# A change to a kernel

A Trainium2 kernel in Tile for eight cores. Each change is traced through the code before it is run; then its result is given, and at the end why.

## The inputs

From the reference program:

~~~python
D_MODEL = 2048
BATCH = 1
SEQ = 512
DEPTH = 1
CHUNK = 64
Q_BLOCK = 2 * CHUNK
MIX_WIDTH = D_MODEL
ATTN_WIDTH = MIX_WIDTH // 2
ATTN_HEADS = 8
ATTN_HEAD_DIM = ATTN_WIDTH // ATTN_HEADS
LRU_WIDTH = MIX_WIDTH - ATTN_WIDTH
LRU_BLOCKS = 8
LRU_BLOCK_DIM = LRU_WIDTH // LRU_BLOCKS
CONV_WIDTH = 4
LRU_C = 8.0
OFF_Q = 0
OFF_K = OFF_Q + ATTN_WIDTH
OFF_V = OFF_K + ATTN_WIDTH
OFF_F = OFF_V + ATTN_WIDTH
OFF_LX = OFF_F + ATTN_HEADS
OFF_LY = OFF_LX + LRU_WIDTH
IN_COLS = OFF_LY + LRU_WIDTH
PEER_HEADS = 8
PEER_N_KEYS = 128
PEER_N_EXPERTS = PEER_N_KEYS * PEER_N_KEYS
PEER_QUERY_DIM = 256
PEER_HALF = PEER_QUERY_DIM // 2
PEER_TOPK = 16
PEER_TOKEN_BLOCK = 128
N_ADA = 6
EPS = 1e-6
kernel_name = 'hymba_fox_rglru_peer_adaln'
_drawn_inputs = setup_float32
def setup_float32(seed: int = 0) -> dict:
    key = jax.random.key(0)
    ks = jax.random.split(key, 26)
    f32 = jnp.float32
    L, D = DEPTH, D_MODEL
    def nrm(k, shape, scale):
        return jax.random.normal(k, shape, f32) * scale
    a0 = jax.random.uniform(ks[12], (L, LRU_WIDTH), f32, 0.9, 0.999) ** (1.0 / LRU_C)
    return {
        'x': nrm(ks[0], (BATCH, SEQ, D), 1.0),
        'c': nrm(ks[1], (BATCH, D), 1.0),
        'w_ada': nrm(ks[2], (L, D, N_ADA * D), 0.5 * D ** -0.5),
        'b_ada': nrm(ks[3], (L, N_ADA * D), 0.01),
        'g_mix': 1.0 + nrm(ks[4], (L, D), 0.05),
        'w_in': nrm(ks[5], (L, D, IN_COLS), D ** -0.5),
        'b_f': jax.random.uniform(ks[6], (L, ATTN_HEADS), f32, 1.0, 4.0),
        'conv_w': nrm(ks[7], (L, CONV_WIDTH, LRU_WIDTH), CONV_WIDTH ** -0.5),
        'conv_b': nrm(ks[8], (L, LRU_WIDTH), 0.01),
        'lru_w_a': nrm(ks[9], (L, LRU_BLOCKS, LRU_BLOCK_DIM, LRU_BLOCK_DIM), LRU_BLOCK_DIM ** -0.5),
        'lru_b_a': nrm(ks[10], (L, LRU_WIDTH), 0.01),
        'lru_w_x': nrm(ks[11], (L, LRU_BLOCKS, LRU_BLOCK_DIM, LRU_BLOCK_DIM), LRU_BLOCK_DIM ** -0.5),
        'lru_b_x': nrm(ks[13], (L, LRU_WIDTH), 0.01),
        'lru_lambda': jnp.log(a0) - jnp.log1p(-a0),
        'g_attn_out': 1.0 + nrm(ks[14], (L, ATTN_WIDTH), 0.05),
        'g_lru_out': 1.0 + nrm(ks[15], (L, LRU_WIDTH), 0.05),
        'w_out': nrm(ks[16], (L, MIX_WIDTH, D), MIX_WIDTH ** -0.5),
        'g_ffn': 1.0 + nrm(ks[17], (L, D), 0.05),
        'peer_w_q': nrm(ks[18], (L, D, PEER_HEADS * PEER_QUERY_DIM), D ** -0.5),
        'peer_k1': nrm(ks[19], (L, PEER_HEADS, PEER_N_KEYS, PEER_HALF), PEER_HALF ** -0.5),
        'peer_k2': nrm(ks[20], (L, PEER_HEADS, PEER_N_KEYS, PEER_HALF), PEER_HALF ** -0.5),
        'peer_u': nrm(ks[21], (L, PEER_N_EXPERTS, D), D ** -0.5),
        'peer_v': nrm(ks[22], (L, PEER_N_EXPERTS, D), 1.0),
        'g_final': 1.0 + nrm(ks[23], (D,), 0.05),
    }
def setup_float32(seed=0):
    import zlib
    import numpy as np
    out = dict(_drawn_inputs(seed))
    spreads = {}
    factors = {'conv_b': 3.893,
     'lru_b_a': 39.652,
     'lru_b_x': 8.0,
     'g_attn_out': 2.847,
     'g_lru_out': 2.672}
    for name, (base, spread) in spreads.items():
        noise = np.random.default_rng([zlib.crc32(name.encode()), seed]).standard_normal(out[name].shape)
        drawn = base * np.exp(spread * noise) if base else spread * noise
        out[name] = __import__('jax').numpy.asarray(drawn.astype(out[name].dtype))
    for name, factor in factors.items():
        out[name] = (out[name] * factor).astype(out[name].dtype)
    return out
def setup_inputs():
    return {k: jnp.asarray(v).astype(jnp.bfloat16) for k, v in setup_float32(0).items()}
~~~

## The kernel

This version passes the check below. Parts that the changes do not touch are left out, as marked.

~~~python
import numpy as np
import concourse.bass as bass
import concourse.tile as tile
from concourse import mybir
F32 = mybir.dt.float32
BF = mybir.dt.bfloat16
U32 = mybir.dt.uint32
ALU = mybir.AluOpType
ACT = mybir.ActivationFunctionType
AX = mybir.AxisListType
GROUPS = [list(range(8))]
A8 = ("core_a", "core_b", "hbm")
EPS = 1e-6
# ... lines 14 to 53 left out
def kernel(tc, ins, outs):
    nc = tc.nc
    x, c, w_ada, b_ada = ins["x"], ins["c"], ins["w_ada"], ins["b_ada"]
    out = outs[0]
    V, S, G, P = nc.vector, nc.scalar, nc.gpsimd, nc.tensor
    pid = nc.partition_id()
# ... lines 60 to 63 left out
    with ExitStack() as es:
        cp = es.enter_context(tc.sbuf_pool(name="const", bufs=1))
        blk = es.enter_context(tc.sbuf_pool(name="blk", bufs=13))
        big = es.enter_context(tc.sbuf_pool(name="big", bufs=1))
        es2 = ExitStack()
        wk = es2.enter_context(tc.sbuf_pool(name="wk", bufs=2))
        tf = es2.enter_context(tc.sbuf_pool(name="tf", bufs=11))
        th = es2.enter_context(tc.sbuf_pool(name="th", bufs=11))
        ps = es.enter_context(tc.psum_pool(name="ps", bufs=8))
        def bank(shape=(128, 512), dt=F32):
            t = ps.tile(list(shape), dt, tag="b", name="pb")
            return t
        def blkt(shape, dt=BF):
            return blk.tile(shape, dt, tag="blk", name="blk")
        cf = cp.tile([128, 512], F32, name="cf")
        cb = cp.tile([128, 576], BF, name="cb")
# ... lines 80 to 85 stand in the diff
        onesb, trib, allb = cb[:, 288:320], cb[:, 320:448], cb[:, 448:576]
        wada_v = w_ada[0, :, :].rearrange("(k p) (j d) -> p k j d", p=128, j=6)
        def load_ada(j):
            t0 = blkt([128, 8, 256])
            t1 = blkt([128, 8, 256])
            for h, t in ((0, t0), (1, t1)):
                nc.sync.dma_start(out=t[:], in_=wada_v[:, 8 * h:8 * h + 8, j, bass.ds(pid * 256, 256)])
            return t0, t1
        def load_x(i):
            t = blkt([128, 2048])
            nc.sync.dma_start(out=t[:], in_=x[0, 128 * i:128 * i + 128, :])
            xt.append(t)
        xt = []
        ada = {}
# ... lines 100 to 111 stand in the diff
        win = big.tile([128, 16, 641], BF, name="win", tag="S1")
        w_in = ins["w_in"][0, :, :].rearrange("(k p) n -> p k n", p=128)
        def load_win(o, d, n):
            nc.sync.dma_start(out=win[:, :, d:d + n], in_=w_in[:, :, bass.ds(pid * n + o, n)])
        load_win(3080, 256, 128)
        def colload(name, src, n=1):
            t = cp.tile([128, n], BF, name=name + "_b")
            with nc.allow_non_contiguous_dma("small"):
                nc.sync.dma_start(out=t[:], in_=src)
            f = cp.tile([128, n], F32, name=name)
            G.tensor_copy(f[:], t[:])
            return f
        def vec(n):
            return ins[n][0, :].rearrange("(p o) -> p o", o=1)
        lam = colload("lam", vec("lru_lambda"))
        cw = colload("cw", ins["conv_w"][0, :, :].rearrange("i c -> c i"), 4)
# ... lines 128 to 130 left out
        lwa = cp.tile([128, 128], BF, name="lwa")
        nc.sync.dma_start(out=lwa[:], in_=ins["lru_w_a"][0, 0, :, :])
        lwx = cp.tile([128, 128], BF, name="lwx")
        nc.sync.dma_start(out=lwx[:], in_=ins["lru_w_x"][0, 0, :, :])
# ... lines 135 to 138 left out
        bf8 = cp.tile([1, 1], BF, name="bf8")
        nc.sync.dma_start(out=bf8[:], in_=ins["b_f"][0:1, bass.ds(pid, 1)])
        bf8f = cp.tile([1, 1], F32, name="bf8f")
        G.tensor_copy(bf8f[:], bf8[:])
        load_win(0, 0, 128)
        load_win(1024, 128, 128)
        gat = colload("gat", vec("g_attn_out"))
# ... lines 146 to 152 stand in the diff
            src = ins["peer_u"][0, 128 * e:128 * e + 128, :]
            if e in PEU:
                nc.sync.dma_start(out=R[:, e % 4, :], in_=src)
                return
            for a in range(4):
                nc.sync.dma_start(out=R[32 * a:32 * a + 32, e % 4, :].rearrange("p (g f) -> p g f", g=4),
                                  in_=src[:, 512 * a:512 * a + 512].rearrange("(g i) f -> i g f", g=4))
# ... lines 160 to 163 left out
        def permute(e, q):
            S.copy(block(e)[:, 4 * q:4 * q + 4, :].rearrange("p m (r j) -> p m r j", r=8),
                   R[:, e % 4, :].rearrange("p (r m j) -> p m r j", r=8, m=16)[:, 4 * q:4 * q + 4])
            if q == 3:
                load_u(e + 4)
        def transpose_q(e, q):
            pb = bank([128, 512], BF)
            for k in range(4):
                P.transpose(pb[:, 128 * k:128 * k + 128], uT[e][:, 4 * q + k, :], identb)
            S.copy(uT[e][:, 4 * q:4 * q + 4, :].rearrange("p k e -> p (k e)"), pb[:])
        def transpose_u(e):
            for q in range(4):
                permute(e, q)
                if q:
                    transpose_q(e, q - 1)
            transpose_q(e, 3)
        fills = [(e, g) for e in range(16) if e not in PEU for g in range(4)]
        def fill(n):
            for _ in range(n):
                e, g = fills.pop(0)
                V.transpose(block(e)[:, :, 32 * g:32 * g + 32],
# ... lines 185 to 192 stand in the diff
        for h in range(2):
            nc.sync.dma_start(out=wo[h][:], in_=ins["w_out"][0, :, :].rearrange("(k p) n -> p k n", p=128)[:, 8 * h:8 * h + 8, :])
        for e in range(4):
            load_u(e)
        xs = big.tile([128, 4, 256], BF, name="xs")
        nc.sync.dma_start(out=xs[:], in_=x[0, :, :].rearrange("(i p) d -> p i d", p=128)[:, :, bass.ds(pid * 256, 256)])
        wq = [R[:, 4 + h, :].rearrange("p (k n) -> p k n", k=8) for h in range(2)]
        for h in range(2):
            for r in range(8):
                nc.sync.dma_start(out=wq[h][16 * r:16 * r + 16], in_=ins["peer_w_q"][0, :, :].rearrange("(r m j) n -> r j m n", r=8, m=16)[r, :, 8 * h:8 * h + 8, :])
        kks = cp.tile([128, 2, 128], BF, name="kks")
        nc.sync.dma_start(out=kks[:, 0, :], in_=ins["peer_k1"][0, 0, :, :])
        nc.sync.dma_start(out=kks[:, 1, :], in_=ins["peer_k2"][0, 0, :, :])
        selt = cp.tile([128, 4, 64], BF, name="selt")
        nc.sync.dma_start(out=selt[:], in_=band_d[bass.ds(448 - pid * 64, 512), :].rearrange("(i p) t -> p i t", p=128))
        gfr = cp.tile([128, 512], BF, name="gfr")
        for q in range(4):
            nc.sync.dma_start(out=gfr[32 * q:32 * q + 32, :], in_=ins["g_final"][512 * q:512 * q + 512].rearrange("(o f) -> o f", o=1).to_broadcast([32, 512]))
        ms = tc.manual_schedule(engines={mybir.EngineType.PE, mybir.EngineType.Activation, mybir.EngineType.DVE})
        ms.__enter__()
        eps_c = cp.tile([128, 1], F32, name="eps_c")
        V.memset(eps_c[:], EPS)
        def rsqrt_mean(dst, src, n):
            S.activation(dst, src, ACT.Ln, scale=1.0 / n, bias=eps_c[:])
            S.activation(dst, dst, ACT.Exp, scale=-0.5)
# ... lines 218 to 222 left out
        def spread(out, hl, i, rhs, start=True, stop=True):
            for b in range(2):
                P.matmul(out, lhsT=hl[:, b, i:i + 1].to_broadcast([128, 128]), rhs=rhs,
                         start=start and b == 0, stop=stop and b == 1)
        def allgather(dst, src, pat="R p f -> S p R f"):
            with tc.collective(replica_groups=GROUPS, shared_outs=[dst], sems=1) as cc:
                (rc,) = cc.sems
                inc = cc.remote_dma_broadcast_einops(dst, src, remote_sem=rc, repeat=pat)
                cc.wait_inc(rc, inc, acquire=[dst])
        def alltoall(dst, src, pat):
            with tc.collective(replica_groups=GROUPS, shared_outs=[dst], sems=1) as cc:
                (rc,) = cc.sems
                inc = cc.remote_dma_broadcast_einops(dst, src, remote_sem=rc, rearrange=pat)
# ... lines 236 to 241 stand in the diff
        V.tensor_copy(scf[:], pc0[:])
        S.activation(sct[:], scf[:], ACT.Tanh, scale=0.5)
        V.tensor_scalar(sct[:], sct[:], 1.0, 0.5, ALU.add, ALU.mult)
        V.tensor_mul(scb[:], sct[:], scf[:])
        S.preload_act_table_set("natural_log_exp_and_others")
        def mod_mm(j):
            pm = bank([1, 256])
# ... lines 249 to 282 stand in the diff
                for k in range(8):
# ... lines 284 to 303 stand in the diff
        S.activation(sp[:, 0:1], sp[:, 0:1], ACT.Ln, bias=1.0)
        V.tensor_scalar(sp[:, 1:2], lam[:], -1.0, 0.0, ALU.mult, ALU.max)
        V.tensor_add(sp[:, 0:1], sp[:, 0:1], sp[:, 1:2])
        V.tensor_scalar(sp[:, 2:3], sp[:, 0:1], 4.0, None, ALU.mult)
        V.tensor_scalar(sp[:, 3:4], sp[:, 0:1], -4.0, None, ALU.mult)
        hb = cp.tile([128, 2], F32, name="hb")
        V.tensor_scalar(hb[:, 0:1], lba[:], 0.5, None, ALU.mult)
        V.tensor_scalar(hb[:, 1:2], lbx[:], 0.5, None, ALU.mult)
        def proj(d):
            pb = bank()
            for k in range(16):
                P.matmul(pb[:], lhsT=win[:, k, d:d + 128], rhs=ht[k], start=(k == 0), stop=(k == 15))
# ... lines 316 to 320 left out
        msg = big.tile([128, 2, 520], BF, name="msg")
# ... lines 322 to 324 left out
        V.tensor_scalar(xc[:], lx[:], cw[:, 3:4], cbv[:], ALU.mult, ALU.add)
        for s in range(1, 4):
            V.scalar_tensor_tensor(xc[:, s:512], lx[:, 0:512 - s], cw[:, 3 - s:4 - s], xc[:, s:512], ALU.mult, ALU.add)
# ... lines 328 to 331 left out
        pr_ = bank()
        P.matmul(pr_[:], lhsT=lwa[:], rhs=xcb[:], start=True, stop=True)
        pi_ = bank()
        P.matmul(pi_[:], lhsT=lwx[:], rhs=xcb[:], start=True, stop=True)
        thr, thi, tz = ftile("thr"), ftile("thi"), ftile("tz")
        S.activation(thr[:], pr_[:], ACT.Tanh, scale=0.5, bias=hb[:, 0:1])
        S.activation(tz[:], thr[:], ACT.Tanh, scale=sp[:, 2:3], bias=sp[:, 2:3])
        S.activation(thi[:], pi_[:], ACT.Tanh, scale=0.5, bias=hb[:, 1:2])
        S.preload_act_table_set("natural_log_exp_and_others")
        aa = ftile("aa")
        S.activation(aa[:], thr[:], ACT.Exp, scale=sp[:, 3:4], bias=sp[:, 3:4])
        V.scalar_tensor_tensor(thi[:], thi[:], 1.0, xc[:], ALU.add, ALU.mult)
        V.tensor_mul(thr[:], aa[:], aa[:])
        V.scalar_tensor_tensor(tz[:], thr[:], 1.0, tz[:], ALU.add, ALU.mult)
        V.tensor_scalar(tz[:], tz[:], 1e-30, None, ALU.max)
        S.activation(tz[:], tz[:], ACT.Ln)
        S.activation(tz[:], tz[:], ACT.Exp, scale=0.5)
        bfb = bank([128, 1])
        P.matmul(bfb[:], lhsT=onesf[0:1, :], rhs=bf8f[:], start=True, stop=True)
        bfc = cp.tile([128, 1], F32, name="bfc")
        V.tensor_copy(bfc[:], bfb[:])
        vn = th.tile([128, 4, 128], BF, name="vn", tag="h")
        fc = wk.tile([128, 4], F32, name="fc", bufs=1)
        for i in range(4):
            pb = bank([128, 129])
            for k in range(16):
                P.matmul(pb[:], lhsT=htt[:, k, 128 * i:128 * i + 128], rhs=win[:, k, 512:641], start=(k == 0), stop=(k == 15))
            S.copy(vn[:, i, :], pb[:, 0:128])
            V.tensor_scalar(fc[:, i:i + 1], pb[:, 128:129], bfc[:], None, ALU.add)
# ... lines 361 to 368 left out
        nls = wk.tile([128, 3], F32, name="nls", bufs=1)
# ... lines 370 to 374 left out
        V.scalar_tensor_tensor(tz[:], tz[:], 0.5, thi[:], ALU.mult, ALU.mult)
        hh = ftile("hh")
        V.tensor_tensor_scan(hh[:], aa[:], tz[:], 0.0, ALU.mult, ALU.add)
        V.tensor_mul(hh[:], hh[:], gl[:])
        sql = htile("sql")
        V.tensor_scalar(msg[:, :, 256:512], hh[:].rearrange("p (u t) -> p u t", u=2), glr[:], None, ALU.mult)
# ... lines 381 to 383 left out
        S.activation(sql[:], hh[:], ACT.Square)
        pcum = bank()
# ... lines 386 to 397 left out
        for i in range(4):
            n = 128 * (i + 1)
            pb = bank()
            P.matmul(pb[:, 0:n], lhsT=qT[:, 128 * i:n], rhs=kT[:, 0:n], start=True, stop=True)
            pl.append(pb)
        prb = []
        def softmax_a(i):
# ... lines 405 to 410 left out
            mx = wk.tile([128, 4], F32, name="mx", bufs=4)
            V.reduce_max(mx[:, 0:1], lg[:, 0:n], axis=AX.X)
            V.tensor_scalar(mx[:, 1:2], mx[:, 0:1], -1.0, None, ALU.mult)
            pr = ftile("pr")
            S.activation(pr[:, 0:n], lg[:, 0:n], ACT.Exp, bias=mx[:, 1:2], accum_out=mx[:, 2:3])
            return pr, mx
        def softmax_b(i, pr, mx):
            n = 128 * (i + 1)
            V.reciprocal(mx[:, 3:4], mx[:, 2:3])
            p = htile("prb")
            V.tensor_scalar(p[:, 0:n], pr[:, 0:n], mx[:, 3:4], None, ALU.mult)
            pt = bank([128, 512], BF)
            for j in range(i + 1):
# ... lines 424 to 430 stand in the diff
            for i in (2 * u, 2 * u + 1):
                for j in range(i + 1):
                    P.matmul(po[:, 128 * (i % 2):128 * (i % 2) + 128], lhsT=vn[:, j, :], rhs=PT[j][:, 128 * i:128 * i + 128],
                             start=(j == 0), stop=(j == i))
            V.tensor_scalar(msg[:, u, 0:256], po[:], gat[:], None, ALU.mult)
            sqa = th.tile([128, 256], BF, name="sqa", tag="h")
            S.activation(sqa[:], po[:], ACT.Square)
            pst = bank([128, 4])
            for i in range(2):
                P.matmul(pst[:, 2 + i:3 + i], lhsT=sql[:, 256 * u + 128 * i:256 * u + 128 * i + 128], rhs=onesb[:, 0:1], start=True, stop=True)
            for i in range(2):
                P.matmul(pst[:, i:i + 1], lhsT=sqa[:, 128 * i:128 * i + 128], rhs=onesb[:, 0:1], start=True, stop=True)
# ... lines 443 to 453 stand in the diff
        s2 = softmax_a(2)
# ... lines 455 to 471 stand in the diff
            for i in range(4):
                P.transpose(pb[:, 128 * i:128 * i + 128], xs[:, i, 128 * h:128 * h + 128], identb)
            S.copy(xsT[:, h, :], pb[:])
# ... lines 475 to 481 stand in the diff
        sqx = wk.tile([128, 2, 512], BF, name="sqx", bufs=1)
        zr = big.tile([128, 2, 16, 258], BF, name="zr", tag="S2")
        g2 = cp.tile([8, 256], F32, name="g2")
        def halves(ap):
            return ap.rearrange("p (a t) -> p a t", a=2)
        def wout_stats(u):
            st = wk.tile([128, 4], F32, name="st")
            V.tensor_reduce(st[:], mrg[:, u, :, 512:520].rearrange("p r (t s) -> p s r t", t=2), axis=AX.XY, op=ALU.add)
            rsm = wk.tile([128, 4], F32, name="rsm")
            rsqrt_mean(rsm[:], st[:], 1024)
            return rsm
        def wout_hilo(rsm):
            return hilo(rsm[:], 4, "rsh")
        def wout_mm(u, h):
            pp = bank([128, 2, 256])
            for a in range(2):
                for r in range(8):
                    P.matmul(pp[:, a, :], lhsT=wo[a][:, r, 128 * h:128 * h + 128], rhs=mrg[:, u, r, 256 * a:256 * a + 256],
                             start=(r == 0), stop=(r == 7))
            return pp
        def wout_scale(u, rsh):
            pb = bank([128, 4, 128])
            for i in range(4):
                spread(pb[:, i, :], rsh, i, identb)
            S.copy(mid[:, 2 + u, :], pb[:].rearrange("p a t -> p (a t)"))
        def wout_post(u, h, pp):
            rsb = halves(mid[:, 2 + u, :])
            x1T = halves(mid[:, u, :])
            t = halves(mid[:, 4 + h, :])
            V.scalar_tensor_tensor(t, pp[:], gcol[:, h:h + 1], rsb, ALU.mult, ALU.mult)
            V.tensor_add(t[:, 0, :], t[:, 0, :], xsT[:, h, 256 * u:256 * u + 256])
            V.tensor_add(x1T[:, h, :], t[:, 0, :], t[:, 1, :])
            S.activation(sqx[:, h, 256 * u:256 * u + 256], x1T[:, h, :], ACT.Square)
            V.tensor_scalar(msg2[:, u, h, 0:256], x1T[:, h, :], gcol[:, 2 + h:3 + h], None, ALU.mult)
        def wout_sums(u):
            ps2 = bank([128, 2])
            for i in range(2):
                for h in range(2):
                    P.matmul(ps2[:, i:i + 1], lhsT=sqx[:, h, 256 * u + 128 * i:256 * u + 128 * i + 128], rhs=onesb[:, 0:1],
# ... lines 521 to 523 left out
        def wout_tail(u, post):
            n = 257 if u == 0 else 256
            with tc.collective(replica_groups=GROUPS, shared_outs=[zst[:, u], zr[:, u]], sems=2) as cc:
                ra, rb = cc.sems
                inc = 0
                for h in range(2):
                    if h:
                        post()
                        wout_sums(u)
                        ia = cc.remote_dma_broadcast_einops(zst[:, u], mst[:, u], remote_sem=ra, repeat="R p f -> S p R f")
                    for a in range(8):
                        inc += cc.remote_dma_broadcast_einops(zr[:, u, 8 * h + a, 0:n], msg2[16 * a:16 * a + 16, u, h, 0:n],
# ... lines 536 to 568 stand in the diff
        kkT = cp.tile([128, 2, 128], BF, name="kkT")
        pkk = bank([128, 2, 128], BF)
        for h in range(2):
            P.transpose(pkk[:, h, :], kks[:, h, :], identb)
        S.copy(kkT[:], pkk[:])
        gbias = cp.tile([128, 16], F32, name="gbias")
        qbias = cp.tile([128, 2], F32, name="qbias")
        rs2b = wk.tile([128, 2, 256], BF, name="rs2b", bufs=1)
        def x1_rows(u):
            for i in range(2):
                pb = bank([128, 256])
                for h in range(2):
                    P.transpose(pb[:, 128 * h:128 * h + 128], mid[:, u, 256 * h + 128 * i:256 * h + 128 * i + 128], identf)
# ... lines 582 to 584 left out
        qq = wk.tile([128, 2, 512], BF, name="qq", bufs=1)
        scs = []
        def h2_stats(u):
            st2 = wk.tile([128, 2], F32, name="st2")
            V.tensor_reduce(st2[:], zst[:, u].rearrange("p r (t s) -> p s r t", t=2), axis=AX.XY, op=ALU.add)
            rs2 = wk.tile([128, 2], F32, name="rs2")
            rsqrt_mean(rs2[:], st2[:], 2048)
# ... lines 592 to 594 left out
        def h2_scale(u, rs2h):
            prs = bank([128, 256])
            for i in range(2):
                spread(prs[:, 128 * i:128 * i + 128], rs2h, i, identb)
            S.copy(rs2b[:, u, :], prs[:])
        def h2_apply(u):
            for g in range(4):
                zg = zr[:, u, 4 * g:4 * g + 4, 0:256]
                V.tensor_tensor(zg, zg, rs2b[:, u, :].unsqueeze(1).to_broadcast([128, 4, 256]), ALU.mult)
        def queries_mm(u, hook=None):
            n = 257 - u
            pq = [bank([128, n]) for _ in range(2)]
            for k in range(16):
                for h in range(2):
                    P.matmul(pq[h][:], lhsT=wq[k // 8][:, k % 8, 128 * h:128 * h + 128], rhs=h2v(k, u), start=(k == 0), stop=(k == 15))
# ... lines 610 to 612 left out
        def queries_out(u, pq):
            for h in range(2):
                if u == 0:
                    V.tensor_copy(qbias[:, h:h + 1], pq[h][:, 256:257])
                V.tensor_scalar(qq[:, h, 256 * u:256 * u + 256], pq[h][:, 0:256], qbias[:, h:h + 1], None, ALU.add)
        def keys(u):
            for i in (2 * u, 2 * u + 1):
                pb = bank([128, 2, 128])
                for h in range(2):
                    P.matmul(pb[:, h, :], lhsT=qq[:, h, 128 * i:128 * i + 128], rhs=kkT[:, h, :], start=True, stop=True)
                sc = wk.tile([128, 2, 128], F32, name="sc", bufs=4)
                S.copy(sc[:], pb[:])
                scs.append(sc)
        gta = big.tile([128, 16, 512], BF, name="gta", tag="S3")
        def score_mm(e, u):
            pb = bank([128, 257 - u])
            for k in range(16):
                P.matmul(pb[:], lhsT=uT[e][:, k, :], rhs=h2v(k, u), start=(k == 0), stop=(k == 15))
            return pb
        def score_act(e, u, pb):
            if u == 0:
                S.copy(gbias[:, e:e + 1], pb[:, 256:257])
            S.activation(gta[:, e, 256 * u:256 * u + 256], pb[:, 0:256], ACT.Gelu_apprx_tanh, bias=gbias[:, e:e + 1])
        def score(e, u):
            score_act(e, u, score_mm(e, u))
        iotai = iotab[:, 0:16]
        v16 = wk.tile([128, 4, 2, 16], F32, name="v16", bufs=1)
        i16 = wk.tile([128, 4, 2, 16], U32, name="i16", bufs=1)
        vs = wk.tile([128, 4, 16], F32, name="vs", bufs=1)
        ic = wk.tile([128, 4, 16], U32, name="ic", bufs=1)
        info = wk.tile([128, 3, 64], BF, name="info", bufs=1)
        nms = wk.tile([128, 4, 4], F32, name="nms", bufs=1)
# ... lines 645 to 657 stand in the diff
            cdf = cd[:].rearrange("p a b -> p (a b)")
            tc2 = wk.tile([128, 256], F32, name="tc2", bufs=1)
            V.max(vs[:, i, 0:8], cdf)
            V.max_index(ic[:, i, 0:8], vs[:, i, 0:8], cdf)
            V.match_replace(tc2[:], vs[:, i, 0:8], cdf, -3.0e38)
            V.max(vs[:, i, 8:16], tc2[:])
            V.max_index(ic[:, i, 8:16], vs[:, i, 8:16], tc2[:])
            V.tensor_scalar(nms[:, i, 0:1], vs[:, i, 0:1], -1.0, None, ALU.mult)
            ifl = wk.tile([128, 2, 16], BF, name="ifl")
            V.tensor_copy(ifl[:], i16[:, i])
            au = wk.tile([128, 2, 16], U32, name="au")
            V.tensor_scalar(au[:, 0, :], ic[:, i, :], 4, None, ALU.logical_shift_right)
            V.tensor_scalar(au[:, 1, :], ic[:, i, :], 15, None, ALU.bitwise_and)
            af = wk.tile([128, 2, 16], BF, name="af")
            V.tensor_copy(af[:], au[:])
            oh = wk.tile([128, 2, 16, 16], BF, name="oh")
            for h in range(2):
                for k8 in range(2):
                    V.tensor_tensor(oh[:, h, :, 8 * k8:8 * k8 + 8], iotae[:, 0:16, :],
                                    af[:, h, 8 * k8:8 * k8 + 8].unsqueeze(1).to_broadcast([128, 16, 8]), ALU.is_equal)
            ohs[i] = oh
            (G if i else V).tensor_tensor(oh[:], oh[:], ifl[:].unsqueeze(3).to_broadcast([128, 2, 16, 16]), ALU.mult)
        def topk_b(i):
            sf = wk.tile([128, 2, 16], F32, name="sf")
            V.tensor_reduce(sf[:], ohs[i][:].rearrange("p h a k -> p h k a"), axis=AX.X, op=ALU.add)
            V.tensor_copy(info[:, 0:2, 16 * i:16 * i + 16], sf[:])
        def topk_softmax():
            ew = wk.tile([128, 4, 16], F32, name="ew", bufs=1)
            for i in range(4):
                S.activation(ew[:, i, :], vs[:, i, :], ACT.Exp, bias=nms[:, i, 0:1], accum_out=nms[:, i, 1:2])
            V.reciprocal(nms[:, :, 2:3], nms[:, :, 1:2])
            V.tensor_tensor(info[:, 2, :].rearrange("p (i k) -> p i k", i=4), ew[:], nms[:, :, 2:3].to_broadcast([128, 4, 16]), ALU.mult)
        iotae = wk.tile([128, 128, 8], BF, name="iotae", bufs=1)
        x1r = wk.tile([128, 4, 256], BF, name="x1r", bufs=1)
        r0 = h2_stats(0)
# ... lines 693 to 699 stand in the diff
        fill(1)
        r1 = h2_hilo(r1)
        pq0 = queries_mm(0, lambda: h2_scale(1, r1))
        h2_apply(1)
        queries_out(0, pq0)
        pb0 = score_mm(0, 0)
        keys(0)
# ... lines 707 to 713 stand in the diff
        x1_rows(0)
        x1_rows(1)
        with tc.collective(replica_groups=GROUPS, shared_outs=[x1r[:], g2[:]], sems=2) as cc:
            ra, rg = cc.sems
            ia = cc.remote_dma_broadcast_einops(x1r[:].rearrange("p i f -> p (i f)"), x1n[:].rearrange("p i f -> p (i f)"),
                                                remote_sem=ra, rearrange="R (S p) f -> S (R p) f")
            ig = cc.remote_dma_broadcast_einops(g2[:], m2[:], remote_sem=rg, repeat="R p f -> S (R p) f")
            cc.wait_inc(ra, ia, acquire=[x1r[:]])
            cc.wait_inc(rg, ig, acquire=[g2[:]])
        W1 = big.tile([128, 10240], BF, name="W1", tag="S1")
# ... lines 724 to 727 left out
        ga2h = cp.tile([8, 256], BF, name="ga2h")
        G.tensor_copy(ga2h[:], g2[:])
        ga2b = big.tile([128, 2048], BF, name="ga2b")
        def ga2_bcast():
            for q in range(4):
                pb = bank()
                for h in range(2):
                    P.matmul(pb[:, 256 * h:256 * h + 256], lhsT=identb[0:8, 2 * q + h:2 * q + h + 1].to_broadcast([8, 128]), rhs=ga2h[:], start=True, stop=True)
                S.copy(ga2b[:, 512 * q:512 * q + 512], pb[:])
        inr = big.tile([128, 8, 192], BF, name="inr")
        def send_info():
            allgather(inr[:], info[:].rearrange("p a b -> p (a b)"))
        tT = []
        wsend = W1[:, 0:8192].rearrange("p (i t) -> p i t", t=64)
        inq = big.tile([128, 12, 8, 16], BF, name="inq")
        def own_tokens():
            V.tensor_copy(inq[:], inr[:].rearrange("p r (a k) -> p a r k", k=16))
            for a in range(3):
                pb = bank([128, 64])
# ... lines 747 to 800 stand in the diff
        for e0, e1 in ((0, 12), (12, 16)):
            for r in range(8):
                gs = gta[:, e0:e1, 64 * r:64 * r + 64]
                V.tensor_tensor(gs, gs, wrc[:, r, e0:e1, :], ALU.mult)
        vt = []
        for e in range(16):
            if e < 13:
                t = blkt([128, 2048])[:]
            elif e < 15:
                t = R[:, e - 9, :]
            else:
                t = wk.tile([128, 2048], BF, name="v15", bufs=1)[:]
            nc.sync.dma_start(out=t, in_=ins["peer_v"][0, 128 * e:128 * e + 128, :])
            vt.append(t)
        pcr = W1[:, 0:8192].rearrange("p (u f) -> p u f", u=4)
        def expert_out(i, w, hook=None):
            py = [bank() for _ in range(2)]
# ... lines 818 to 822 left out
            def mm(e, q):
                P.matmul(py[q][:], lhsT=gta[:, e, 128 * i:128 * i + 128], rhs=vt[e][:, c0 + 512 * q:c0 + 512 * q + 512],
                         start=(e == 0), stop=(e == 15))
            def send(a, b):
                alltoall(pcr[:, 2 + i % 2, a:b], pcr[:, i % 2, a:b], "R (S p) f -> S (R p) f")
# ... lines 828 to 845 left out
        def finish_a(i):
            ry = pcr[:, 2 + i % 2, :]
            pf = bank()
            for q in range(4):
                P.matmul(pf[32 * q:32 * q + 32, :], lhsT=sela, rhs=ry[:, 512 * q:512 * q + 512], start=True, stop=True,
                         tile_position=(0, 32 * q))
            xx = wk.tile([128, 512], F32, name="xx", bufs=1)
            jk = wk.tile([128, 512], BF, name="jk", bufs=1)
# ... lines 854 to 891 left out
~~~

## The check

Each version is built for the chip and then run in the instruction-level simulator with its race detector on. The run must end, and the outputs must be finite and agree with the reference within bounds. A version can fail by a data race, a semaphore race, a deadlock, NaN or inf, wrong values, a read of memory that it has not written, or a refusal by the build. The simulator fills memory that was never written with NaN and refuses most reads of bytes that still belong to an earlier tile. Tile gives a tile its slot at its first write; tiles of one tag take their slots in the order in which the code first writes them, while other ready work may be reordered; a deadlock over slots is found when the kernel is built. The race detector takes semaphore waits and drains, with what follows from them, as order. Queue order serves between TensorE's matmuls and transposes, except in the row-tile case below; on another engine it does not order a compute instruction's write after an earlier compute instruction's read, whatever the distance. It also counts as data races, when nothing orders them, two engines on one PSUM bank and 32-partition quadrant, reads included; two matmuls from different row tiles of one tiling mode into one bank and quadrant; and two Pool instructions in which different Q7 cores both read or both write the same 16 partitions, the cores being counted from each operand's start partition. A wait on an engine's compute instruction covers its earlier compute instructions. Most reads of SBUF or PSUM bytes last written under another tensor's name are refused, padding included.

## Change 1, to the kernel above

~~~diff
--- before.py
+++ after.py
@@ -80,6 +80,11 @@
         c_r = cp.tile([16, 128], BF, name="c_r")
         nc.sync.dma_start(out=c_r[:], in_=c[0, :].rearrange("(k p) -> k p", p=128))
         nc.sync.dma_start(out=cb[:], in_=cb_d[:, :])
+        vr = cp.tile([16, 128], BF, name="vr")
+        nc.sync.dma_start(out=vr[0:12, :].rearrange("(j h) p -> j h p", j=6),
+                          in_=b_ada[0, :].rearrange("(j d) -> j d", j=6)[:, bass.ds(pid * 256, 256)].rearrange("j (h p) -> j h p", h=2))
+        for n, name in ((12, "g_mix"), (14, "g_ffn")):
+            nc.sync.dma_start(out=vr[n:n + 2, :], in_=ins[name][0, bass.ds(pid * 256, 256)].rearrange("(h p) -> h p", h=2))
         identf, onesf = cf[:, 0:128], cf[:, 128:256]
         maskf, bsf = cf[:, 256:384], cf[:, 384:512]
         identb, iotab, sela = cb[:, 0:128], cb[:, 128:256], cb[:, 256:288]
@@ -100,12 +105,8 @@
         ada[1] = load_ada(1)
         load_x(0)
         ada[0] = load_ada(0)
-        brow = cp.tile([1, 6, 256], BF, name="brow")
-        nc.sync.dma_start(
-            out=brow[:],
-            in_=b_ada[0:1, :].rearrange("o (j d) -> o j d", j=6)[:, :, bass.ds(pid * 256, 256)])
-        gmixr = cp.tile([1, 256], BF, name="gmixr")
-        nc.sync.dma_start(out=gmixr[:], in_=ins["g_mix"][0:1, bass.ds(pid * 256, 256)])
+        brow = cp.tile([1, 256], BF, name="brow")
+        nc.sync.dma_start(out=brow[:], in_=b_ada[0:1, bass.ds(pid * 256 + 5 * 2048, 256)])
         for i in range(1, 4):
             load_x(i)
         nc.sync.dma_start(out=cf[:], in_=cf_d[:, :])
@@ -146,7 +147,7 @@
         glr = colload("glr", vec("g_lru_out"))
         R = big.tile([128, 6, 2048], BF, name="R")
         uT = {}
-        PEU = (1, 5, 7, 8)
+        PEU = (1, 4, 5, 6, 7)
         def load_u(e):
             if e >= 16:
                 return
@@ -185,8 +186,6 @@
                             R[:, e % 4, 512 * g:512 * g + 512].rearrange("p (r m j) -> p m r j", r=2, m=16))
                 if g == 3:
                     load_u(e + 4)
-        gffnr = cp.tile([1, 256], BF, name="gffnr")
-        nc.sync.dma_start(out=gffnr[:], in_=ins["g_ffn"][0:1, bass.ds(pid * 256, 256)])
         for j in (2, 4, 3, 5):
             ada[j] = load_ada(j)
         wo = [blkt([128, 8, 256]) for _ in range(2)]
@@ -236,6 +235,9 @@
                 cc.wait_inc(rc, inc, acquire=[dst])
         pc0 = bank([128, 16], BF)
         P.transpose(pc0[:], c_r[:], identb[0:16, 0:16])
+        pvr = bank([128, 16], BF)
+        P.transpose(pvr[:], vr[:], identb[0:16, 0:16])
+        bcol = cp.tile([128, 16], F32, name="bcol")
         scf = cp.tile([128, 16], F32, name="scf")
         sct = cp.tile([128, 16], F32, name="sct")
         scb = cp.tile([128, 16], BF, name="scb")
@@ -249,34 +251,38 @@
             for k in range(16):
                 P.matmul(pm[:], lhsT=scb[:, k:k + 1], rhs=ada[j][k // 8][:, k % 8, :], start=(k == 0), stop=(k == 15))
             return pm
+        def mod_col(j):
+            pm = bank([128, 2])
+            for h in range(2):
+                for k in range(16):
+                    P.matmul(pm[:, h:h + 1], lhsT=ada[j][k // 8][:, k % 8, 128 * h:128 * h + 128], rhs=scb[:, k:k + 1],
+                             start=(k == 0), stop=(k == 15))
+            return pm
+        def mod_shift(dst, pm, j):
+            V.tensor_tensor(dst, pm[:], bcol[:, 2 * j:2 * j + 2], ALU.add)
         def mod_scale(dst, pm, j, g):
-            r = wk.tile([1, 256], F32, name="modrow")
-            V.tensor_tensor(r[:], pm[:], brow[:, j, :], ALU.add)
-            V.scalar_tensor_tensor(dst, r[:], 1.0, g, ALU.add, ALU.mult)
-        def to_cols(g, j, name):
-            pb = bank([128, 2, 8])
-            for h in range(2):
-                P.matmul(pb[:, h, :], lhsT=g[:, 256 * j + 128 * h:256 * j + 128 * h + 128], rhs=identf[0:8, 0:8],
-                         start=True, stop=True)
-            t = cp.tile([128, 16], F32, name=name)
-            V.tensor_copy(t[:].rearrange("p (r h) -> p h r", h=2), pb[:])
-            return t
-        m1 = cp.tile([1, 512], F32, name="m1")
-        mod_scale(m1[:, 0:256], mod_mm(1), 1, gmixr[:])
-        pm0 = mod_mm(0)
-        V.tensor_tensor(m1[:, 256:512], pm0[:], brow[:, 0, :], ALU.add)
-        g1 = cp.tile([8, 512], F32, name="g1")
-        allgather(g1[:], m1[:], "R p f -> S (R p) f")
-        ssx = cp.tile([128, 4], F32, name="ssx")
+            mod_shift(dst, pm, j)
+            V.scalar_tensor_tensor(dst, dst, 1.0, bcol[:, g:g + 2], ALU.add, ALU.mult)
+        m1 = cp.tile([128, 4], F32, name="m1")
+        V.tensor_copy(bcol[:], pvr[:])
+        mod_scale(m1[:, 0:2], mod_col(1), 1, 12)
+        mod_shift(m1[:, 2:4], mod_col(0), 0)
+        g1 = cp.tile([128, 8, 4], F32, name="g1")
+        allgather(g1[:], m1[:])
+        ssx = cp.tile([128, 4, 2], F32, name="ssx")
         rsx = cp.tile([128, 4], F32, name="rsx")
         htt = big.tile([128, 16, 512], BF, name="htt", tag="S2")
         ht = [htt[:, k, :] for k in range(16)]
         def x_stat(i):
             junk = big.tile([128, 2048], BF, name="junk", tag="S3")
-            r = rsx[:, i:i + 1]
-            S.activation(junk[:], xt[i][:], ACT.Square, accum_out=ssx[:, i:i + 1])
-            rsqrt_mean(r, ssx[:, i:i + 1], 2048)
-            V.tensor_scalar(xt[i][:], xt[i][:], r, None, ALU.mult)
+            r, c = rsx[:, i:i + 1], 1408
+            S.activation(junk[:, 0:c], xt[i][:, 0:c], ACT.Square, accum_out=ssx[:, i, 0:1])
+            V.scalar_tensor_tensor(junk[:, c:], xt[i][:, c:], 1.0, xt[i][:, c:], ALU.mult, ALU.mult, accum_out=ssx[:, i, 1:2])
+            V.tensor_scalar(ssx[:, i, 1:2], ssx[:, i, 1:2], 1.0 / 2048, EPS, ALU.mult, ALU.add)
+            S.activation(r, ssx[:, i, 0:1], ACT.Ln, scale=1.0 / 2048, bias=ssx[:, i, 1:2])
+            S.activation(r, r, ACT.Exp, scale=-0.5)
+        def x_scale(i):
+            V.tensor_scalar(xt[i][:], xt[i][:], rsx[:, i:i + 1], None, ALU.mult)
         def x_tr(i, engines):
             for h in range(2):
                 pb = bank([128, 8, 128], BF)
@@ -284,20 +290,23 @@
                     P.transpose(pb[:, k, :], xt[i][:, 1024 * h + 128 * k:1024 * h + 128 * k + 128], identb)
                 (V.tensor_copy if engines[h] == "V" else S.copy)(htt[:, 8 * h:8 * h + 8, 128 * i:128 * i + 128], pb[:])
         x_stat(0)
+        x_scale(0)
         x_stat(1)
+        x_scale(1)
         x_tr(0, "VV")
         x_stat(2)
-        x_tr(1, "VV")
+        x_scale(2)
+        x_tr(1, "VA")
         x_stat(3)
         x_tr(2, "AV")
-        G1 = to_cols(g1, 0, "G1c")
-        sh1 = to_cols(g1, 1, "sh1c")
+        x_scale(3)
         x_tr(3, "AV")
         for k in range(16):
+            ga, gb = g1[:, k // 2, k % 2:k % 2 + 1], g1[:, k // 2, 2 + k % 2:3 + k % 2]
             if k % 3 == 2:
-                S.activation(ht[k], ht[k], ACT.Identity, scale=G1[:, k:k + 1], bias=sh1[:, k:k + 1])
+                S.activation(ht[k], ht[k], ACT.Identity, scale=ga, bias=gb)
             else:
-                V.tensor_scalar(ht[k], ht[k], G1[:, k:k + 1], sh1[:, k:k + 1], ALU.mult, ALU.add)
+                V.tensor_scalar(ht[k], ht[k], ga, gb, ALU.mult, ALU.add)
         sp = cp.tile([128, 4], F32, name="sp")
         S.activation(sp[:, 0:1], lam[:], ACT.Abs)
         S.activation(sp[:, 0:1], sp[:, 0:1], ACT.Exp, scale=-1.0)
@@ -424,7 +433,6 @@
                 P.transpose(pt[:, 128 * j:128 * j + 128], p[:, 128 * j:128 * j + 128], identb)
             for j in range(i + 1):
                 S.copy(PT[j][:, 128 * i:128 * i + 128], pt[:, 128 * j:128 * j + 128])
-        mga = cp.tile([1, 768], F32, name="mga")
         mrg = big.tile([128, 2, 8, 520], BF, name="mrg", tag="S3")
         def merge(u):
             po = bank([128, 256])
@@ -443,11 +451,12 @@
             V.tensor_copy(msg[:, u, 512:516], pst[:])
             V.tensor_sub(msg[:, u, 516:520], pst[:], msg[:, u, 512:516])
             allgather(mrg[:, u], msg[:, u])
+        msg2 = big.tile([128, 2, 2, 258], BF, name="msg2")
         m2 = cp.tile([1, 256], F32, name="m2")
         gcol = cp.tile([128, 6], F32, name="gcol")
         s0 = softmax_a(0)
         s1 = softmax_a(1)
-        pm2 = mod_mm(2)
+        pm2 = mod_col(2)
         softmax_b(0, *s0)
         softmax_b(1, *s1)
         merge(0)
@@ -455,17 +464,18 @@
         permute(1, 0)
         permute(1, 1)
         s3 = softmax_a(3)
+        mod_shift(gcol[:, 0:2], pm2, 2)
         fill(1)
-        pm4 = mod_mm(4)
+        pm4 = mod_col(4)
         transpose_q(1, 0)
         transpose_q(1, 1)
-        pm3 = mod_mm(3)
         softmax_b(2, *s2)
-        V.tensor_tensor(mga[:, 0:256], pm2[:], brow[:, 2, :], ALU.add)
+        pm3 = mod_col(3)
         softmax_b(3, *s3)
-        mod_scale(mga[:, 256:512], pm4, 4, gffnr[:])
+        mod_scale(gcol[:, 2:4], pm4, 4, 14)
+        mod_shift(gcol[:, 4:6], pm3, 3)
         merge(1)
-        V.tensor_tensor(mga[:, 512:768], pm3[:], brow[:, 3, :], ALU.add)
+        V.tensor_copy(msg2[:, 0, :, 256:257], gcol[:, 4:6].unsqueeze(2))
         xsT = big.tile([128, 2, 512], BF, name="xsT")
         for h in range(2):
             pb = bank([128, 512], BF)
@@ -475,7 +485,6 @@
         es2.close()
         wk = es.enter_context(tc.sbuf_pool(name="wk2", bufs=2, reuse_waits="tile"))
         mid = big.tile([128, 10, 512], F32, name="mid", tag="S1")
-        msg2 = big.tile([128, 2, 2, 258], BF, name="msg2")
         mst = wk.tile([128, 2, 4], BF, name="mst", bufs=1)
         zst = wk.tile([128, 2, 8, 4], BF, name="zst", bufs=1)
         x1n = big.tile([128, 4, 256], BF, name="x1n")
@@ -536,33 +545,25 @@
                                                               remote_sem=rb, repeat="R p f -> S (R p) f")
                 cc.wait_inc(ra, ia, acquire=[zst[:, u]])
                 cc.wait_inc(rb, inc, acquire=[zr[:, u]])
-        def mod_cols(a, b):
-            pgc = bank([128, 6])
-            for j in range(a, b):
-                P.matmul(pgc[:, j:j + 1], lhsT=mga[:, 128 * j:128 * j + 128], rhs=onesf[0:1, 0:1], start=True, stop=True)
-            V.tensor_copy(gcol[:, a:b], pgc[:, a:b])
         rs0 = wout_stats(0)
-        fill(1)
+        ppa = wout_mm(0, 0)
         rsh0 = wout_hilo(rs0)
-        mod_cols(0, 6)
-        V.tensor_copy(msg2[:, 0, :, 256:257], gcol[:, 4:6].unsqueeze(2))
-        ppa = wout_mm(0, 0)
         wout_scale(0, rsh0)
         ppb = wout_mm(0, 1)
         fill(2)
         wout_post(0, 0, ppa)
+        wout_tail(0, lambda: wout_post(0, 1, ppb))
+        rs1 = wout_stats(1)
+        ppa = wout_mm(1, 0)
+        fill(1)
+        rsh1 = wout_hilo(rs1)
+        wout_scale(1, rsh1)
+        ppb = wout_mm(1, 1)
         permute(1, 2)
         permute(1, 3)
         transpose_q(1, 2)
         transpose_q(1, 3)
-        wout_tail(0, lambda: wout_post(0, 1, ppb))
-        rs1 = wout_stats(1)
         fill(1)
-        rsh1 = wout_hilo(rs1)
-        ppa = wout_mm(1, 0)
-        wout_scale(1, rsh1)
-        ppb = wout_mm(1, 1)
-        fill(2)
         wout_post(1, 0, ppa)
         pm5 = mod_mm(5)
         wout_tail(1, lambda: wout_post(1, 1, ppb))
@@ -645,13 +646,14 @@
         ohs = {}
         def topk_a(i):
             sc = scs[i]
-            for h in range(2):
-                tm = wk.tile([128, 128], F32, name="tm", bufs=1)
-                V.max(v16[:, i, h, 0:8], sc[:, h, :])
-                V.max_index(i16[:, i, h, 0:8], v16[:, i, h, 0:8], sc[:, h, :])
-                V.match_replace(tm[:], v16[:, i, h, 0:8], sc[:, h, :], -3.0e38)
-                V.max(v16[:, i, h, 8:16], tm[:])
-                V.max_index(i16[:, i, h, 8:16], v16[:, i, h, 8:16], tm[:])
+            tm = wk.tile([128, 2, 128], F32, name="tm", bufs=1)
+            for f in (lambda h: V.max(v16[:, i, h, 0:8], sc[:, h, :]),
+                      lambda h: V.max_index(i16[:, i, h, 0:8], v16[:, i, h, 0:8], sc[:, h, :]),
+                      lambda h: V.match_replace(tm[:, h, :], v16[:, i, h, 0:8], sc[:, h, :], -3.0e38),
+                      lambda h: V.max(v16[:, i, h, 8:16], tm[:, h, :]),
+                      lambda h: V.max_index(i16[:, i, h, 8:16], v16[:, i, h, 8:16], tm[:, h, :])):
+                for h in range(2):
+                    f(h)
             cd = wk.tile([128, 16, 16], F32, name="cd", bufs=1)
             V.tensor_tensor(cd[:], v16[:, i, 0, :].unsqueeze(2).to_broadcast([128, 16, 16]),
                             v16[:, i, 1, :].unsqueeze(1).to_broadcast([128, 16, 16]), ALU.add)
@@ -693,7 +695,7 @@
         fill(1)
         r0 = h2_hilo(r0)
         h2_scale(0, r0)
-        V.tensor_tensor(m2[:], pm5[:], brow[:, 5, :], ALU.add)
+        V.tensor_tensor(m2[:], pm5[:], brow[:], ALU.add)
         h2_apply(0)
         fill(1)
         r1 = h2_stats(1)
@@ -707,7 +709,7 @@
         score_act(0, 0, pb0)
         pq1 = queries_mm(1)
         V.tensor_copy(iotae[:], iotab.unsqueeze(2).to_broadcast([128, 128, 8]))
-        fill(1)
+        fill(12 - (44 - len(fills)))
         topk_a(0)
         queries_out(1, pq1)
         score(0, 1)
@@ -747,54 +749,51 @@
                 for i in range(4):
                     P.matmul(pb[:], lhsT=inq[:, 4 * a + i, :, :].rearrange("p r k -> p (r k)"), rhs=selt[:, i, :],
                              start=(i == 0), stop=(i == 3))
-                t = wk.tile([128, 64], BF, name=f"tT{a}", bufs=1)
+                t = wk.tile([128, 64], F32 if a else BF, name=f"tT{a}", bufs=1)
                 V.tensor_copy(t[:], pb[:])
                 tT.append(t)
         def weights(t8):
-            o2 = wk.tile([128, 128, 8], BF, name="o2", bufs=2)
+            o2 = wk.tile([128, 8, 128], BF, name="o2", bufs=2)
             o1 = wk.tile([128, 128, 8], BF, name="o1", bufs=2)
-            tb = [tT[a][:, 8 * t8:8 * t8 + 8].unsqueeze(1).to_broadcast([128, 128, 8]) for a in range(3)]
-            V.tensor_tensor(o1[:], iotae[:], tb[0], ALU.is_equal)
-            V.tensor_tensor(o2[:], iotae[:], tb[1], ALU.is_equal)
-            V.tensor_tensor(o2[:], o2[:], tb[2], ALU.mult)
+            V.tensor_tensor(o1[:], iotae[:], tT[0][:, 8 * t8:8 * t8 + 8].unsqueeze(1).to_broadcast([128, 128, 8]), ALU.is_equal)
+            for u in range(8):
+                t = 8 * t8 + u
+                V.tensor_scalar(o2[:, u, :], iotab, tT[1][:, t:t + 1], tT[2][:, t:t + 1], ALU.is_equal, ALU.mult)
             for g in range(2):
                 pb = bank([128, 4, 128])
                 for u in range(4):
-                    P.matmul(pb[:, u, :], lhsT=o2[:, :, 4 * g + u], rhs=o1[:, :, 4 * g + u], start=True, stop=True)
+                    P.matmul(pb[:, u, :], lhsT=o2[:, 4 * g + u, :], rhs=o1[:, :, 4 * g + u], start=True, stop=True)
                 t4 = 2 * t8 + g
                 S.copy(wsend[:, :, 4 * t4:4 * t4 + 4], pb[:].rearrange("p t i -> p i t"))
         if True:
             for e in range(1, 16):
                 if e == 1:
+                    topk_a(1)
                     topk_b(0)
-                    fill(5)
-                    topk_a(1)
                 if e == 2:
                     keys(1)
-                    fill(1)
+                    topk_a(2)
                     topk_b(1)
-                    topk_a(2)
-                if e in (3, 5, 6):
-                    transpose_u({3: 5, 5: 7, 6: 8}[e])
-                if e == 4:
-                    fill(4)
+                    topk_a(3)
                     topk_b(2)
-                    topk_a(3)
                     fill(1)
                     topk_b(3)
                     topk_softmax()
                     send_info()
-                if e == 6:
-                    fill(7)
-                if e == 9:
+                    fill(8)
+                if 1 <= e <= 4:
+                    transpose_u(e + 3)
+                if e == 8:
                     own_tokens()
+                if 9 <= e < 13:
+                    for t8 in range(2 * (e - 9), 2 * (e - 8)):
+                        weights(t8)
+                    fill(min(6, len(fills)))
+                if e == 13:
                     ga2_bcast()
-                if 10 <= e < 14:
-                    for t8 in range(2 * (e - 10), 2 * (e - 9)):
-                        weights(t8)
-                    fill(min(4 + e // 11, len(fills)))
                 score(e, 0)
                 score(e, 1)
+        assert not fills
         wrc = R[:, 0:4, :].rearrange("p a (b i t) -> p (a b) i t", b=2, i=16)
         alltoall(R[:, 0:4, :].rearrange("p a (b f) -> p (a b) f", b=2), wsend.rearrange("p (s i) t -> p s (i t)", s=8),
                  "R p S f -> S p R f")
~~~

### Trace

**1. Hunks in order.**
- `vr` [16,128] bf16 loaded by DMA: rows 0–11 `b_ada`, 12–13 `g_mix`, 14–15 `g_ffn`. `brow` shrinks to [1,256], `gmixr` and `gffnr` go.
- `PEU` becomes (1, 4, 5, 6, 7).
- `pvr` bank and `bcol`; `mod_col`, `mod_shift`, new `mod_scale`; `m1` is [128,4], `g1` [128,8,4]; `to_cols` goes.
- `x_stat` splits its square sum between ACT and DVE; `x_scale` is new.
- `mga` and `mod_cols` go; `gcol` is written directly; `msg2` is allocated earlier.
- W-out order and fills are moved.
- `topk_a` interleaves the halves with a wider `tm`; the fill before `topk_a(0)` becomes computed.
- `tT[1]`, `tT[2]` become F32; `o2` is [128,8,128].
- The expert loop has a new order of top-k, fills, transposes and weights.

**2. vr.** Does column 2j+h hold the right bias? Source `j (h p) -> j h p` and row 2j+h agree; after `P.transpose(pvr[:], vr[:], identb[0:16, 0:16])`, partition p of column 2j+h is element 128h+p of slice j. Columns 12 and 14 are the gains, matching `mod_scale(..., 1, 12)` and `(..., 4, 14)`. The index arithmetic is right. One doubt stays: `vr[0:12, :].rearrange("(j h) p -> j h p", j=6)` steps partitions in dim 1, which the Trainium skill's DMA page says mis-addresses on the chip. Dims j and h step 2 rows and 1 row, so they are one uniform row walk; whether the builder folds them is not printed. If not, odd rows stay unwritten and NaN would follow. This is possible rather than certain.

**3. mod_col.** Can the second column's `start` spoil the first? Column h=0 finishes all 16 matmuls before h=1 begins. By the PSUM page, `first_mm` clears bits and not data, so column 0 survives; nothing accumulates onto it afterwards. Operands: lhsT [128,128], rhs [128,1], output [128,1]. Closed.

**4. Modulation timing.** `V.tensor_copy(bcol[:], pvr[:])` precedes every `mod_shift` in the DVE order. `m1[:, 0:2]` is the scale, 2:4 the shift. Feature k = 2R+h, so `g1[:, k // 2, k % 2]` and `2 + k % 2` select rank, half and kind: k=0 gives (0,0) and (0,2), k=7 gives (3,1) and (3,3), k=15 gives (7,1) and (7,3). `gcol[:, 0:2]`, 2:4 and 4:6 all precede `wout_post` and the `msg2` copy. In that copy both sides are [128,2,1]. `brow[:]` starts at `pid * 256 + 5 * 2048`, slice 5, as `pm5` needs.

**5. x_stat.** The sums cover columns 0–1407 and 1408–2047. The DVE part becomes sum/2048 + EPS and enters `ACT.Ln` as bias: ln((A+B)/2048 + EPS). `x_scale(3)` precedes `x_tr(3, "AV")`, and each other scale precedes its transposes. Values agree.

**6. Top-k and weights.** The `oh` tag has two slots. Order is a(0), a(1), b(0), a(2), b(1), a(3), b(2), b(3): at a(2) slot 0 was freed by b(0), at a(3) slot 1 by b(1). No cycle. In `weights`, both pointer scalars are F32 [128,1], so they share a dtype; `o2[:, 4 * g + u, :]` is [128,128]. Closed.

**7. Fills: the count.** Which rows does each fill read? `fill` reads `R[:, e % 4, ...]` and calls `load_u(e + 4)` at g == 3; `permute` calls `load_u(e + 4)` at q == 3. The list is blocks 0, 2, 3, 8, 9, 10, 11, 12, 13, 14, 15, four quarters each, 44 in all. Printed fills before the computed one: 1 in attention; 2, 1, 1 in W-out; then 1 before `h2_hilo(r0)`, 1 after `h2_apply(0)`, 1 before `h2_hilo(r1)`, making 8. `fill(12 - (44 - len(fills)))` runs 4. Twelve are done: blocks 0, 2, 3, so blocks 4, 6, 7 are loaded in slots 0, 2, 3. `permute(1, 3)` has loaded block 5 into slot 1.

**8. Fills: the expert loop.** At e=1, `transpose_u(4)` permutes slot 0, then `load_u(8)` refills it. At e=2 `fill(1)` does block 8 g0, which is loaded. Then `fill(8)` does 8 g1–g3, 9 g0–g3, 10 g0. Is block 9 in slot 1? Its only load is `load_u(5 + 4)` from `permute(5, 3)`, which belongs to `transpose_u(e + 3)` at e=2. That call stands after `fill(8)` in the same trip. So the four quarters of block 9 are transposed from slot 1 while it still holds block 5.

Could the DMA run ahead? Dependencies follow the traced program order, and the load of 9 is traced later, so no schedule gives the fill block 9's data.

**9. What follows.** At 9 g3, `load_u(13)` overwrites slot 1. Next `transpose_u(5)` permutes slot 1, which now holds block 13, into `uT[5]`, then loads 9. Later fills of block 13 read slot 1 holding block 9. Block 10 g0 read slot 2, which holds block 6 until `transpose_u(6)` at e=3 loads 10. So `uT[5]`, `uT[9]`, `uT[13]` and a quarter of `uT[10]` carry other experts' rows. All those bytes were written under the name `R`, so no read is refused, and the tile waits order every access, so there is no race. `assert not fills` holds: 44−21 = 23 remain, and four trips of up to 6 finish them.

**10. Does it reach the output?** `score` uses `uT[e]` in `gta`, which `wrc` weights and `expert_out` multiplies with `vt[e]`. Blocks 5, 9, 13 and part of 10 are over three of the sixteen blocks, with the right `peer_v` rows. Top-16 choices over 8 heads for 512 tokens land there often, and `peer_v` is drawn at scale 1. The error is finite and of the size of those terms.

**11. Remaining places.** `ppa` before `wout_hilo` holds one more bank for a short while. `msg2` stays in `big`, and `es2.close()` does not touch it. `rs1` precedes its use. The `block` helper is among the left-out lines, but it only names destinations.

**12. Weighing.** The certain fault on every schedule is `fill(8)` ahead of `transpose_u(5)`: finite, wrong expert rows. The `vr` DMA walk is a possible earlier fault giving NaN, dependent on how the builder lowers it. The forecast is a run that ends without a race and misses the reference.

Verdict before the run: it gives wrong values (chance of passing: 6 in 100).

### Result

The version read memory that it had not written, or went out of bounds.

~~~text
concourse.bass_interp.WorkerFailure: Worker process crashed during simulation: 1 (exit code 1), 2 (exit code 1), 3 (exit code 1), 4 (exit code 1), 5 (exit code 1), 6 (exit code 1), 7 (exit code 1)
Worker 1 raised ValueError: vr_127: access pattern [[256, 6], [1, 256]] at element offset 0, with 2-byte elements, spans bytes [0, 512) of each partition, counted from the tensor's first byte there, but the tensor's bytes there are [0, 256). On trn2 a run past the end does not wrap into the next partition: it lands on whatever is allocated after the tensor in the same one. Keep the access inside the tensor, or allocate one tensor that covers the whole range
(The other workers' errors are in this exception's `raised`, and on stderr.)
~~~

## Why change 1 failed

Another version passed the same check. Against the failing version:

~~~diff
--- before.py
+++ after.py
@@ -81,10 +81,12 @@
         nc.sync.dma_start(out=c_r[:], in_=c[0, :].rearrange("(k p) -> k p", p=128))
         nc.sync.dma_start(out=cb[:], in_=cb_d[:, :])
         vr = cp.tile([16, 128], BF, name="vr")
-        nc.sync.dma_start(out=vr[0:12, :].rearrange("(j h) p -> j h p", j=6),
-                          in_=b_ada[0, :].rearrange("(j d) -> j d", j=6)[:, bass.ds(pid * 256, 256)].rearrange("j (h p) -> j h p", h=2))
+        for h in range(2):
+            nc.sync.dma_start(out=vr[6 * h:6 * h + 6, :],
+                              in_=b_ada[0, :].rearrange("(j d) -> j d", j=6)[:, bass.ds(pid * 256 + 128 * h, 128)])
         for n, name in ((12, "g_mix"), (14, "g_ffn")):
-            nc.sync.dma_start(out=vr[n:n + 2, :], in_=ins[name][0, bass.ds(pid * 256, 256)].rearrange("(h p) -> h p", h=2))
+            for h in range(2):
+                nc.sync.dma_start(out=vr[n + h:n + h + 1, :], in_=ins[name][0:1, bass.ds(pid * 256 + 128 * h, 128)])
         identf, onesf = cf[:, 0:128], cf[:, 128:256]
         maskf, bsf = cf[:, 256:384], cf[:, 384:512]
         identb, iotab, sela = cb[:, 0:128], cb[:, 128:256], cb[:, 256:288]
@@ -259,7 +261,7 @@
                              start=(k == 0), stop=(k == 15))
             return pm
         def mod_shift(dst, pm, j):
-            V.tensor_tensor(dst, pm[:], bcol[:, 2 * j:2 * j + 2], ALU.add)
+            V.tensor_tensor(dst, pm[:], bcol[:, j:12:6], ALU.add)
         def mod_scale(dst, pm, j, g):
             mod_shift(dst, pm, j)
             V.scalar_tensor_tensor(dst, dst, 1.0, bcol[:, g:g + 2], ALU.add, ALU.mult)
@@ -780,7 +782,9 @@
                     topk_b(3)
                     topk_softmax()
                     send_info()
-                    fill(8)
+                    fill(3)
+                if e in (3, 4):
+                    fill(4)
                 if 1 <= e <= 4:
                     transpose_u(e + 3)
                 if e == 8:
~~~

The fault is the first load of `vr`: `out=vr[0:12, :].rearrange("(j h) p -> j h p", j=6)`. A row of `vr` is 128 bf16, 256 bytes. In flat elements the view is [256, 6], [128, 2], [1, 128]. Its h step is a whole row, and the message prints h and p folded into one run: `[[256, 6], [1, 256]]`. Dim 0 names every second row, and 256 elements of 2 bytes span [0, 512) of a partition where `vr` has [0, 256). The check of bounds refuses this before any bias is used.

The deciding rule is in the message and in the Trainium skill's DMA page: an SBUF-side DMA takes its partition from dim 0 only, and later steps run on inside that row. A chip would be harmed by that page's account: the h=1 halves would overwrite whatever follows `vr`, and rows 1, 3, … 11 would stay unwritten.

The repair cures it. Two loads write `vr[6 * h:6 * h + 6, :]`, each a plain run of rows, and `bcol[:, j:12:6]` follows the new order, reading columns j and j+6. Splitting the gain loads is not needed for this fault: `vr[n:n + 2, :]` already steps one row in dim 0.

The trace in hindsight. Step 2 quoted the right line and the right warning, then softened them to a doubt: "Dims j and h step 2 rows and 1 row, so they are one uniform row walk". That is true of the rows, but it saves the load only if j and h merge, which the step left open. Equally, h (step 128, count 2) and p (step 1, count 128) merge into 256 contiguous elements, and unmerged the h dim still steps a partition outside dim 0, which the DMA page forbids. Only one of the three readings is harmless. The step also expected NaN, though the run past the 256-byte row is an access out of bounds. Step 12 then ranked it as merely possible.

Steps 7 to 10 recount correctly: twelve fills before the loop, then `fill(8)` reaching block 9 before `permute(5, 3)` loads it. That second fault was not run. The passing version lacks it: `fill(3)` ends block 8, and `fill(4)` at e=3 and e=4 takes blocks 9 and 10 after their loads.

To carry over. When a DMA's SBUF side is a rearranged view that splits the partition axis in two, write out its steps and counts: any dim after the first that steps a whole row runs past the tensor's row in the same partition.
